# A change to a kernel

A Trainium2 kernel in raw Bass. Each change is traced through the code before it is run; then its result is given, and at the end why.

## The inputs

From the reference program:

~~~python
D_MODEL = 1024
BATCH = 1
SEQ = 256
DEPTH = 4
N_MIXERS = 3
N_A = (DEPTH + 2) // 3
N_B = (DEPTH + 1) // 3
N_C = DEPTH // 3
EPS = 1e-6
GM_CHUNK = 128
GM_GROUPS = 8
GM_INNER = 2 * D_MODEL
GM_GROUP_DIM = GM_INNER // GM_GROUPS
MLA_HEADS = 8
MLA_Q_RANK = D_MODEL // 4
MLA_KV_RANK = D_MODEL // 8
MLA_NOPE = 128
MLA_ROPE = 64
MLA_V = 128
ROPE_THETA = 10000.0
ATTN_BLOCK = 128
HG_HEADS = 8
HG_DK = 128
HG_DV = D_MODEL // HG_HEADS
HG_CHUNK = 64
FF_DIM = 2816
CONV_W = 3
DEPTH_2 = 2
D_MIX = D_MODEL
GROUP_DIM = 64
W_A = D_MIX // 4
W_SSD = D_MIX // 2
W_CONF = D_MIX - W_A - W_SSD
A_CONV = 3
SSD_HEAD_DIM = 64
SSD_HEADS = W_SSD // SSD_HEAD_DIM
SSD_GROUPS = 2
SSD_STATE = 128
SSD_CONV = 4
SSD_CHUNK = 128
SSD_XBC = W_SSD + 2 * SSD_GROUPS * SSD_STATE
CONF_KERNEL = 31
IN_COLS = 3 * W_A + W_SSD + SSD_XBC + SSD_HEADS + 2 * W_CONF
D_FF = ((8 * D_MODEL // 3 + 127) // 128) * 128
N_EXPERTS = 8
TOP_K = 2
D_FF_EXPERT = 7 * D_MODEL // 2
MOE_BLOCK = 128
EPS_2 = 1e-5
def setup_inputs(seed=0):
    out = dict(first_inputs(seed))
    for name, value in second_inputs(seed + 1).items():
        if name != "x":
            out[name + "_2"] = value
    return out
def setup_inputs(seed=0):
    import zlib
    import numpy as np
    out = dict(_drawn_inputs(seed))
    spreads = {}
    factors = {'conf_ln_g_2': 3.507,
     'conf_ln_b_2': 4.223,
     'norm_final_2': 8.125,
     'mla_q_norm_g': 3.006,
     'ssd_norm_w_2': 3.172,
     'norm_ffn_2': 2.934}
    for name, (base, spread) in spreads.items():
        noise = np.random.default_rng([zlib.crc32(name.encode()), seed]).standard_normal(out[name].shape)
        drawn = base * np.exp(spread * noise) if base else spread * noise
        out[name] = __import__('jax').numpy.asarray(drawn.astype(out[name].dtype))
    for name, factor in factors.items():
        out[name] = (out[name] * factor).astype(out[name].dtype)
    return out
~~~

## The kernel

This version passes the check below. Parts that the changes do not touch are left out, as marked.

~~~python
from contextlib import ExitStack
import concourse.bass as bass
from concourse import mybir
import numpy as np
F32 = mybir.dt.float32
I32 = mybir.dt.int32
ALU = mybir.AluOpType
ACT = mybir.ActivationFunctionType
AX_X = mybir.AxisListType.X
P = 128
TOK = 256
D = 1024
KD = D // P
DEPTH, DEPTH_2 = 4, 2
EPS, EPS_2 = 1e-6, 1e-5
FF = 2816
KF = FF // P
# ... lines 18 to 39 left out
UP_CHUNKS = [(4, 512), (4, 512), (4, 512), (2, 256)]
UP_SLOTS, DOWN_SLOTS = 14, 7
SLOTS = UP_SLOTS + DOWN_SLOTS
SLOT = 4096
# ... lines 44 to 52 left out
LEVELS = [128, 64, 32, 16, 8, 4, 2, 1]
NEG = -1e30
RING = 4
SLAB_TILES = 16
ADA_TILES = 6 * D // P
# ... lines 58 to 63 stand in the diff
    "mla_a": (2, 16), "mla_qb": (2, 12), "mla_kvb": (1, 16), "mla_o": (4, 16),
    "hg_in": (16, 16), "hg_o": (4, 16), "ff_up": (KF, 16), "ff_down": (9, 16), "ff_last": (4, KF // 2),
    "hy_in": (11, 16), "hy_out": (4, 16), "sw_up": (KF, 16), "sw_down": (9, 16), "sw_last": (4, KF // 2),
}
def expert_order():
    yield 0, 0
    for group in GROUPS:
        for c in range(len(UP_CHUNKS)):
            for r in group:
                if r:
                    yield r, c
                elif c + 1 < len(UP_CHUNKS):
# ... lines 76 to 80 left out
class ExpertCounts:
    def __init__(self):
# ... lines 83 to 85 left out
        for step in [None] + list(expert_order()) + ["end"]:
            if step not in (None, "end"):
# ... lines 88 to 90 left out
                if c != "down":
                    self.made[step], self.parts[step] = made, parts
                    self.bank_made[step] = [bank.get(u, 0) for u in range(units_of(r))]
# ... lines 94 to 97 left out
            jobs = {None: [("gather", 0)], "end": [("scatter", LAST_BATCH)]}.get(step) or SIDE.get(step, [])
            for kind, which in jobs:
                banks = {"gather": [6, 7][:(units_of(which) + 1) // 2], "flip": [6], "scatter": [7, 6, 7, 6]}[kind]
                for part, b in enumerate(banks):
                    self.number[kind, which, part] = n
                    self.needs[kind, which, part] = held.get(b, 0)
# ... lines 104 to 106 left out
def program_order(stages):
    out = []
    for kind, i in stages:
        if kind == "gmlp":
            out += [("gm_in", i // 3), ("gm_out", i // 3)]
        elif kind == "mla":
            out += [("mla_a", 0), ("mla_qb", 0), ("mla_kvb", 0), ("mla_o", 0)]
        elif kind == "hgrn":
            out += [("hg_in", 0), ("hg_o", 0)]
        elif kind == "ffn":
            out += [("ff_up", i), ("ff_down", i), ("ff_last", i)]
        elif kind == "hybrid":
            out += [("hy_in", i), ("hy_out", i)]
        elif kind == "swiglu":
# ... lines 121 to 124 left out
STAGES = [("ada", 0), ("gmlp", 0), ("ffn", 0), ("mla", 1), ("ffn", 1), ("hgrn", 2), ("ffn", 2),
          ("gmlp", 3), ("ffn", 3), ("final_1", 0),
          ("hybrid", 0), ("swiglu", 0), ("hybrid", 1), ("moe", 1), ("final_2", 0)]
def column_layout():
    at, n = {}, 0
    for name, cols in [
        ("ada_b", DEPTH * 48), ("mix_g", DEPTH * KD), ("ffn_g", DEPTH * KD),
        ("gm_ln_g", 2 * KG), ("gm_ln_b", 2 * KG), ("q_norm", 2), ("kv_norm", 1), ("hg_lb", DEPTH * KD),
        ("hg_norm", 1), ("ff_conv", DEPTH * KF * 8), ("final_g", KD), ("norm_mix_2", 2 * KD),
# ... lines 134 to 142 left out
CONST = {"ident": 0, "ones": P, "mean": 3 * P, "tri": 4 * P, "mask": 5 * P, "neg": 13 * P, "sel": 14 * P,
# ... lines 144 to 148 left out
VEC_FIRST = DEPTH * 48 + DEPTH * KD
PAIRS = KF // 2
# ... lines 151 to 157 stand in the diff
GM_SEVENS = range(3, GM_GROUPS + 1)
def up_banks(m):
# ... lines 160 to 162 left out
class Count:
    def __init__(self, sem):
        self.sem = sem
# ... lines 166 to 172 left out
    def wait(self, eng, n=1):
        self.seen[eng] = self.seen.get(eng, 0) + n
        eng.wait_ge(self.sem, self.seen[eng])
    def now(self, eng):
        return self.seen.get(eng, 0)
    def skip(self, eng, n):
        self.seen[eng] = self.seen.get(eng, 0) + n
def build(nc, ins, out, stages=STAGES):
    order = program_order(stages)
    first_slab, n = {}, 0
    for sec in order:
        first_slab[sec] = n
        n += SLABS[sec[0]][0]
    with ExitStack() as ctx:
        def sb(name, shape, dt=F32):
            return ctx.enter_context(nc.sbuf_tensor(name, shape, dt))
        def sem(name):
            return ctx.enter_context(nc.semaphore(name))
        ring = sb("ring", [P, RING, SLAB_TILES * P])
# ... lines 192 to 198 left out
        S = sb("S", [P, 2, TOK])
# ... lines 200 to 205 left out
        first_slot = sb("first_slot", [P, SLOT])
# ... lines 207 to 209 left out
        mod = sb("mod", [P, DEPTH * 48])
        cact = sb("cact", [P, D])
# ... lines 212 to 238 left out
        spatial_ready = sem("spatial_ready")
# ... lines 240 to 245 stand in the diff
        pe_done = Count(sem("pe_done"))
# ... lines 247 to 317 left out
        def norm_of(kind, i):
# ... lines 319 to 323 left out
            m = i * 48 + (24 if kind == "ffn" else 0)
            return fresh, m, COL["ffn_g" if kind == "ffn" else "mix_g"] + i * KD, m + KD, m + 2 * KD
        def early(kind, i):
            return kind in ("gmlp", "ffn", "mla", "hgrn", "hybrid", "swiglu") and (kind, i) != ("gmlp", 0)
        def run(do):
            for kind, i in stages:
                if kind == "final_1":
                    do["two_norms"]()
                elif kind != "ada" and (kind, i) != ("hybrid", 0):
                    do["norm"](kind, i)
                if not kind.startswith("final"):
# ... lines 335 to 347 stand in the diff
        hy_l = B[:, 24:36, :].rearrange("p a c -> p (a c)").rearrange("p (h c) -> p h c", h=SSD_HEADS)
# ... lines 349 to 368 left out
        last_out = first_slab[("hy_out", 1)]
        pair_free = [max((b - last_out) % RING for b in (2 * q, 2 * q + 1)) + 1 for q in range(2)]
        ring_order = sorted(range(2), key=lambda q: pair_free[q])
        slot_of = [first_slot[:, :], flat_a[:, KE * P:KE * P + SLOT], HT[:, :, :].rearrange("p a t -> p (a t)"),
# ... lines 373 to 388 left out
        A4 = A[:, 0:KF, :].rearrange("p (k j) (t c) -> p k j t c", j=2, t=2)
# ... lines 390 to 392 left out
        assert counts.slots == RANKS * SLOTS
# ... lines 394 to 414 left out
        def slots_before(r, c):
            if isinstance(r, int):
                return counts.slot[r, c]
            return r * SLOTS + (UP_SLOTS if c == "down" else sum(n for n, _ in UP_CHUNKS[:c]))
# ... lines 419 to 430 left out
        h_total = KD * sum(kind not in ("ada", "final_1", "moe") for kind, _ in stages)
        block = ctx.enter_context(nc.Block())
        def bank_uses(name):
            n = SLABS[name][0]
            who = {"gm_in": "act", "mla_a": "act", "mla_qb": "act", "mla_kvb": "act", "hg_in": "act"}.get(name, "dve")
            banks = {"gm_out": 4, "ff_down": 3, "ff_last": 1, "sw_down": 3, "sw_last": 1, "mla_qb": 6}.get(name, n)
            return banks, who
        before, total = {}, dict(freed)
# ... lines 439 to 453 left out
        def _(sp):
# ... lines 455 to 458 left out
            first_pairs = ins["w_ada"][0:ADA_FIRST].rearrange("(q k) p c -> k p q c", q=2)
# ... lines 460 to 469 left out
            for name, use in order:
                n, tiles = SLABS[name]
                g0 = first_slab[(name, use)]
# ... lines 473 to 478 stand in the diff
                    sp.dma_start(dtw[:, :], ins["w_dt"][use]).then_inc(dt_ready, 16)
# ... lines 480 to 506 left out
            def slots(r, c, e):
                at = slots_before(r, c)
                first, count = (UP_SLOTS, DOWN_SLOTS) if c == "down" else (sum(n for n, _ in UP_CHUNKS[:c]), UP_CHUNKS[c][0])
                for j in range(count):
# ... lines 511 to 514 left out
                    elif at + j >= BUFFERS:
                        sp.wait_ge(moe_used, at + (j - BUFFERS + 1))
                    elif at + j == 0:
                        continue
                    elif at + j == 4:
                        sp.wait_ge(slab_done, last_out + 1)
                    elif at + j == 5:
                        sp.wait_ge(slab_done, last_out + pair_free[ring_order[0]])
                    elif at + j == 6:
                        sp.wait_ge(slab_done, slabs_before_moe)
                    elif at + j == 7:
# ... lines 526 to 550 left out
                sp.dma_start(out[:, 2 * m:2 * m + 2, :], H[:, 2 * m:2 * m + 2, :]).then_inc(out_done, 16)
            sp.wait_ge(out_done, 64)
# ... lines 553 to 572 stand in the diff
            def slab_wait(g, r=0):
# ... lines 574 to 577 left out
            def bank_wait(sec, m, r=0):
                _, who = bank_uses(sec[0])
# ... lines 580 to 594 left out
            def first_product(sec, shifted, sums):
                g0 = first_slab[sec]
# ... lines 597 to 613 left out
            def gemm(sec, slabs=None, behind=lambda: None):
                g0 = first_slab[sec]
                count = slabs or SLABS[sec[0]][0]
                for t in range(1, min(4, count)):
# ... lines 618 to 623 left out
                s = min(4, count)
                rounds = (count - s) // 4
# ... lines 626 to 632 left out
                for t in range(s, count):
# ... lines 634 to 636 left out
            def gemm_deep(sec, src, kt, per_tile, tile_wait):
                g0 = first_slab[sec]
# ... lines 639 to 656 left out
            def sevens(g, banks, sums, values, summed, lo, hi, count, wait_values, by_token=False):
# ... lines 658 to 663 left out
                for n, (bank, at, stationary, kind, moving) in enumerate(jobs):
                    if n == 2 and wait_values:
                        values_summed.wait(pe)
                    elif n == 3:
                        weights_summed.wait(pe)
                    for k in range(lo, hi):
                        a, b = stationary[:, kind, k - lo, :], moving(k)
                        last = mm(bank[:, at * P:(at + 1) * P], b if by_token else a, a if by_token else b,
                                  start=(n in (0, 2) and k == 0), stop=(n in (6, 5) and k == count - 1))
                last.then_inc(slab_done, 1)
            def gemm_seven(sec, part_wait):
                g0 = first_slab[sec]
# ... lines 676 to 683 left out
            def gemm_up(sec):
                g0 = first_slab[sec]
                for t in range(1, KF):
# ... lines 687 to 689 left out
                    if t in UP_SEVENS[sec]:
                        sevens(g, up_banks(t), up_s[t % 2], H4, lambda n, k: up_t[:, n, k, :], 0, KD // 2, KD // 2, t == UP_SEVENS[sec][0])
                    elif t == 1:
# ... lines 693 to 695 left out
            def gemm_last(sec, src, before_banks):
                g0 = first_slab[sec]
                pe.wait_ge(free_dve, before_banks)
                for j in range(2):
                    for part in range(2):
                        g = g0 + 2 * j + part
                        slab_wait(g)
                        for k in range(PAIRS):
                            kk = part * PAIRS + k
                            last = mm(ps[2 + j][:, 0:TOK], ring[:, g % RING, k * P:(k + 1) * P], src[:, kk, :],
                                      start=(kk == 0), stop=(kk == KF - 1))
                        last.then_inc(slab_done, 1)
            def gemm_out(sec, src, tile_wait=None):
                g0 = first_slab[sec]
                for m in range(4):
                    slab_wait(g0 + m)
                    if tile_wait is None and m == 0:
                        banks_back(sec)
                    elif tile_wait is not None:
                        pe.wait_ge(free_act, before[sec]["act"] - 3 + m)
                    for j in range(2):
                        bank = ps[7][:, 0:TOK] if m == 3 and j else ps[m][:, j * TOK:(j + 1) * TOK]
                        for k in range(KD):
                            if tile_wait is not None and m == 0 and j == 0:
# ... lines 720 to 749 left out
            def norm(kind, i):
                _, shift, _, _, _ = norm_of(kind, i)
                if kind == "moe":
                    return
                if early(kind, i):
                    first_product(first_section(kind, i), shift is not None, summed)
# ... lines 756 to 759 left out
                elif kind == "final_2":
# ... lines 761 to 769 left out
            def gmlp(i):
                j = i // 3
                sec, g0 = ("gm_in", j), first_slab[("gm_in", j)]
                if i == 0:
                    banks_back(sec)
                    for k in range(KD):
                        for n, (lo, _) in enumerate(FIRST_PARTS):
# ... lines 777 to 836 left out
                g0 = first_slab[("gm_out", j)]
# ... lines 838 to 852 left out
            def ffn(i):
                gemm_up(("ff_up", i))
                gemm_seven(("ff_down", i), lambda lo, hi: g_ready.wait(pe, 2 * (hi - lo)))
                gemm_last(("ff_last", i), A, before[("ff_down", i)]["dve"] + 1)
            def swiglu(_):
                gemm_up(("sw_up", 0))
                plain = UP_SEVENS["sw_up", 0][0]
# ... lines 860 to 865 left out
            def mla(i):
                sec, g0 = ("mla_a", 0), first_slab[("mla_a", 0)]
# ... lines 868 to 872 left out
                for s in range(2):
                    g = first_slab[sec] + s
# ... lines 875 to 893 left out
                g = first_slab[sec]
# ... lines 895 to 932 left out
                pe.wait_ge(free_act, before[("mla_o", 0)]["act"] - 4)
# ... lines 934 to 936 left out
                pe.wait_ge(free_act, before[("mla_o", 0)]["act"])
# ... lines 938 to 944 left out
                gemm_out(("mla_o", 0), B[:, 40:48, :], lambda k: head_copied.wait(pe) if k >= HEADS - 2 else None)
            def hgrn(i):
                sec, g0 = ("hg_in", 0), first_slab[("hg_in", 0)]
# ... lines 948 to 1001 left out
                for p in range(16):
# ... lines 1003 to 1005 left out
                    elif p == 12:
                        outputs()
                    elif p == 13:
# ... lines 1009 to 1012 left out
                gemm_out(("hg_o", 0), B[:, 32:40, :], product_wait)
            def hybrid(i):
                sec, g0 = ("hy_in", i), first_slab[("hy_in", i)]
# ... lines 1016 to 1131 left out
            def moe(_):
# ... lines 1133 to 1251 left out
                def down(r):
# ... lines 1253 to 1258 left out
                    elif y_bank_free[r]:
                        pe.wait_ge(y_done, 4 * y_bank_free[r])
                    for q in range(DOWN_SLOTS):
# ... lines 1262 to 1267 left out
                        for i in range(4):
                            if halves and i == 0:
                                pe.wait_ge(half_ready, r * 16 + (16 - 16 * RANKS))
                            elif halves and i == 2:
                                slot_ready(r, n)
                            f = 4 * q + i
                            for u in range(nu):
                                for g in range(4):
                                    bank, col = (bank0 + u, 0) if loop else (bank0 + u // 2, (u % 2) * TOK)
                                    last = mm(ps[bank][g * UNIT:(g + 1) * UNIT, col:col + TOK], hidden_t(r, f, u),
                                              slot[:, i * D + g * TOK:i * D + (g + 1) * TOK],
# ... lines 1279 to 1303 left out
            run({"norm": norm, "two_norms": two_norms, "ada": lambda _: None, "gmlp": gmlp, "ffn": ffn, "mla": mla, "hgrn": hgrn,
                 "hybrid": hybrid, "swiglu": swiglu, "moe": moe})
        @block.scalar
        def _(act):
# ... lines 1308 to 1313 left out
            def evac(sec, func, dst):
                g0 = first_slab[sec]
                count = SLABS[sec[0]][0]
                y0_made.wait(act)
                af(dst(0), first, func).then_inc(free_act, 1)
                for t in range(1, min(4, count)):
# ... lines 1320 to 1322 left out
                rounds = count // 4 - 1
# ... lines 1324 to 1331 left out
                for t in range(s, count):
# ... lines 1333 to 1336 left out
            def tiles(buf, m0=0):
                return lambda m: buf[:, bass.ds(m * 2 + m0, 2), :].rearrange("p a t -> p (a t)")
            def norm(kind, i):
                _, shift, _, _, _ = norm_of(kind, i)
# ... lines 1341 to 1344 left out
                af(small[:, 24:26], ps[{"moe": 5, "final_2": 3}.get(kind, 6)][:, 0:2], ACT.Sqrt, bias=eps[:, 0:1] if shift is not None else eps[:, 1:2])\
                    .then_inc(root_done.tick(), 1)
                if (kind, i) == ("gmlp", 0):
                    dve_act.wait(act)
                    for k in range(KD):
                        act.wait_ge(ada_used, 2 * k + 2)
# ... lines 1351 to 1356 left out
                elif shift is not None:
# ... lines 1358 to 1366 left out
            def ada(_):
# ... lines 1368 to 1372 left out
            def gmlp(i):
                j = i // 3
                g0 = first_slab[("gm_in", j)]
# ... lines 1376 to 1407 left out
            def ffn(i):
                sec = ("ff_up", i)
                g0 = first_slab[sec]
                f0 = before[sec]["dve"]
                for m in range(KF):
                    seven = m in UP_SEVENS[sec]
# ... lines 1414 to 1416 left out
                    elif m:
# ... lines 1418 to 1423 left out
                    for half in range(2):
                        c = COL["ff_conv"] + i * KF * 8 + m * 8 + half * 4
# ... lines 1426 to 1437 left out
            def swiglu(_):
                g0 = first_slab[("sw_up", 0)]
                y0_made.wait(act)
                af(C[:, 0, 0, :], S[:, 0, :], ACT.Silu).then_inc(silu_done.sem, 1)
                for m in range(1, KF):
                    if m in UP_SEVENS["sw_up", 0]:
# ... lines 1444 to 1449 left out
            def mla(_):
                g0 = first_slab[("mla_a", 0)]
# ... lines 1452 to 1465 left out
                g = first_slab[("mla_qb", 0)]
                for m in range(6):
# ... lines 1468 to 1477 left out
                    if m == 2:
                        latent_summed.wait(act)
                        af(small[:, 24:26], ps[6][:, 0:2], ACT.Sqrt, bias=eps[:, 0:1], scale=D / Q_RANK)
                        af(small[:, 26:28], ps[6][:, 2:4], ACT.Sqrt, bias=eps[:, 0:1], scale=D / KV_RANK)\
                            .then_inc(latent_root.tick(), 1)
                latent_scales.wait(act)
                g = first_slab[("mla_kvb", 0)]
# ... lines 1485 to 1510 left out
            def hgrn(_):
                dve_act.wait(act)
                af(lbs[:, 0:4, :], lbs[:, 0:4, :], ACT.Exp).then_inc(act_done.tick(), 1)
                g0 = first_slab[("hg_in", 0)]
# ... lines 1515 to 1591 left out
            def hybrid(i):
                sec, g0 = ("hy_in", i), first_slab[("hy_in", i)]
# ... lines 1594 to 1631 left out
                af(small[:, 24:28], ps[4][:, 0:4], ACT.Sqrt, bias=eps[:, 1:2], scale=D / 256)\
# ... lines 1633 to 1636 left out
                af(small[:, 28:30], ps[7][:, 0:2], ACT.Sqrt, bias=eps[:, 1:2], scale=D / W_CONF)\
# ... lines 1638 to 1643 left out
            def moe(_):
# ... lines 1645 to 1689 left out
            run({"norm": norm, "two_norms": two_norms, "ada": ada, "gmlp": gmlp, "ffn": ffn, "mla": mla, "hgrn": hgrn,
                 "hybrid": hybrid, "swiglu": swiglu, "moe": moe})
# ... lines 1692 to 1697 stand in the diff
            def wide(ap, n):
                return ap.rearrange("p (o t) -> p o t", o=1).to_broadcast([P, n, TOK])
# ... lines 1700 to 1718 left out
            def u_tiles(nxt, k, n):
                for t in range(k, k + n):
                    if nxt[0] == "final_1":
                        col = V("norm_mix_2", t)
                    else:
                        _, shift, gain, _, _ = norm_of(*nxt)
                        col = acol[:, t:t + 1] if shift is not None else vec[:, gain + t:gain + t + 1]
                    ins = ts(U[:, t, 0:TOK], X[:, t, :], col, None, ALU.mult)
                ins.then_inc(u_ready.tick(), 1)
            def next_columns(nxt):
                _, shift, gain, scale, _ = norm_of(*nxt)
                if shift is not None:
# ... lines 1731 to 1749 left out
            def gm_weight_sums(j, n):
                g = first_slab["gm_out", j] + n
# ... lines 1752 to 1754 left out
            def weight_sums(sec, n):
                lo, hi = PAIR_PARTS[n % 3]
                g = first_slab[sec] + n
# ... lines 1758 to 1760 left out
            def up_weight_sums(sec, m):
                if m in UP_SEVENS[sec]:
                    g = first_slab[sec] + m
                    dve.wait_ge(slab_done, g - 1)
                    sums_of_weights(g, up_s[m % 2], KD // 2)
            def up_value_sums(sec, m):
                if m == 1 and UP_SEVENS[sec]:
                    dve.wait_ge(slab_done, first_slab[sec] + 2)
# ... lines 1769 to 1786 left out
            def up_together(sec, m, first, second):
                dve.wait_ge(slab_done, first_slab[sec] + m + 1)
# ... lines 1789 to 1791 left out
            def residual(sec, per_bank, gated, nxt, between=lambda m: None, gain=None, seven=None, pairs=UP_PAIRS):
                g0 = first_slab[sec]
# ... lines 1794 to 1797 left out
                elif seven:
                    g1 = first_slab[seven]
# ... lines 1800 to 1810 left out
                ahead = nxt[0] in ("final_1", "moe") or early(*nxt)
                for m in range(3):
                    between(m)
# ... lines 1814 to 1819 left out
                    if gain is not None:
# ... lines 1821 to 1827 left out
                between(3)
# ... lines 1829 to 1835 left out
                if gain is not None:
# ... lines 1837 to 1848 left out
                if gain is not None:
# ... lines 1850 to 1854 left out
            def first_values(sec, shifted):
                step(nc.vector.tensor_copy(R[:, :], ps[6][:, TOK:512]))
                dve.wait_ge(slab_done, first_slab[sec] + 1)
# ... lines 1858 to 1867 left out
            def norm(kind, i):
# ... lines 1869 to 1871 left out
                if shift is not None:
                    if not early(kind, i):
                        stt(out=acol[:, :], in0=mod[:, scale:scale + KD], scalar=1.0, in1=vec[:, gain:gain + KD],
                            op0=ALU.add, op1=ALU.mult)
                    if gate < ADA_FIRST or gate >= ADA_TILES // 2:
# ... lines 1877 to 1882 left out
                for k in range(KD):
                    to = T if shift is not None else H
                    if early(kind, i):
                        ins = tt(to[:, k, :], U[:, k, 0:TOK], ps[6][:, TOK:512], ALU.mult)
                    else:
                        col = acol[:, k:k + 1] if shift is not None else vec[:, gain + k:gain + k + 1]
                        ins = stt(out=to[:, k, :], in0=X[:, k, :], scalar=col, in1=ps[6][:, TOK:512],
                                  op0=ALU.mult, op1=ALU.mult)
                    if shift is not None:
# ... lines 1892 to 1894 left out
                if early(kind, i):
                    first_values(first_section(kind, i), shift is not None)
# ... lines 1897 to 1911 left out
            def ada_tile(w, n):
# ... lines 1913 to 1921 stand in the diff
            def ada(_):
# ... lines 1923 to 1930 left out
                for k in range(KD):
                    dve.wait_ge(ada_first[k], 16)
                    for q in range(2):
                        ada_tile(B[:, 8 * k + 4 * q:8 * k + 4 * q + 4, :].rearrange("p a t -> p (a t)"), q * KD + k)\
                            .then_inc(ada_used, 1)
# ... lines 1936 to 1942 left out
            def value_slabs(j):
                g0, f0, first = first_slab["gm_in", j], before["gm_in", j]["act"], GM_SEVENS[0]
                sums_of_weights(g0 + first, gm_s[first % 2], KD // 2)
# ... lines 1946 to 1951 stand in the diff
                    v = v_tok[:, :, (m - 1) * TOK:m * TOK]
# ... lines 1953 to 1957 left out
            def gmlp(i):
# ... lines 1959 to 1961 left out
                if i == 0:
                    for n in range(ADA_FIRST, ADA_FIRST + 4):
                        ada_next(n)
# ... lines 1965 to 1967 left out
                if i == 0:
                    for n in range(ADA_FIRST + 4, ADA_FIRST + 8):
                        ada_next(n)
# ... lines 1971 to 1976 stand in the diff
                step(ts(small[:, 16:18], small[:, 16:18], 1.0 / GM_INNER, None, ALU.mult))
# ... lines 1978 to 1980 left out
                for t in range(2):
                    ins = stt(out=T[:, :, :].rearrange("p a t -> p (a t)"), in0=v_tok[:, t, :], scalar=1.0,
                              in1=v_tok[:, t, :], op0=ALU.mult, op1=ALU.mult, accum_out=small[:, 18 + t:19 + t])
# ... lines 1984 to 1989 stand in the diff
                        ins = stt(out=sv_row[:, 2 * g + d, :], in0=ps[4 + g // 4][:, (g % 4) * P:(g % 4 + 1) * P],
# ... lines 1991 to 1995 left out
                if i == 0:
                    ada_bias(ADA_FIRST, ADA_FIRST + 8)
                    gate_columns(ADA_FIRST)
# ... lines 1999 to 2004 stand in the diff
                            row = sv_row[:, 2 * g + d:2 * g + d + 1, :].to_broadcast([P, 2, P])
                            ins = stt(out=B[:, 16 + 2 * g + d, :].rearrange("p (c t) -> p c t", c=2),
                                      in0=ps[6 + g % 2][:, 2 * d * P:2 * (d + 1) * P].rearrange("p (c t) -> p c t", c=2),
                                      scalar=V("gm_ln_g", j * KG + 2 * g + d), in1=row, op0=ALU.mult, op1=ALU.add)
# ... lines 2009 to 2014 stand in the diff
                    if i and q == 1:
# ... lines 2016 to 2021 stand in the diff
                        sums_of_values(A4[:, 4:8], gm_t[1])
                    if i == 0:
                        ada_next(ADA_FIRST + 12 + 2 * q)
# ... lines 2025 to 2030 stand in the diff
                    if i == 0 and m < 3:
                        for n in range(ADA_FIRST + 20 + 4 * m, ADA_FIRST + 24 + 4 * m):
                            ada_next(n)
                        if m == 2:
                            ada_bias(ADA_FIRST + 8, ADA_TILES)
                residual(("gm_out", j), 2, True, ("ffn", i), between, seven=("gm_out", j) if i else None)
# ... lines 2037 to 2050 left out
            def ffn(i):
                sec = ("ff_up", i)
                def taps(m):
                    seven = m in UP_SEVENS[sec]
# ... lines 2055 to 2058 left out
                    dve.wait_ge(act_conv, i * KF + m + 1)
                    for d in (1, 2):
                        for half in range(2):
                            c = COL["ff_conv"] + i * KF * 8 + m * 8 + half * 4
# ... lines 2063 to 2065 left out
                        if d == 1:
                            ins.then_inc(conv_step, 1)
                            dve.wait_ge(conv_step, i * KF + m + 1)
# ... lines 2069 to 2077 left out
                n = (i + 1) * ADA_TILES
                def made(count):
                    dve.wait_ge(g_ready.sem, i * KF + count)
                for m in range(KF):
                    if m in UP_SEVENS[sec]:
# ... lines 2083 to 2086 left out
                    if m:
                        product(m - 1)
# ... lines 2089 to 2096 stand in the diff
                silu_done.skip(dve, KF)
                value_sums(2, made)
                def between(m):
# ... lines 2100 to 2112 stand in the diff
            def swiglu(_):
                s0 = silu_done.now(dve)
                plain = UP_SEVENS["sw_up", 0][0]
# ... lines 2116 to 2122 left out
                def made(n):
                    dve.wait_ge(free_dve, before[("sw_up", 0)]["dve"] + plain)
                    dve.wait_ge(g_ready.sem, DEPTH * KF + n - plain)
                for m in range(KF):
# ... lines 2127 to 2132 left out
                    elif m == KF - 2:
                        weight_sums(("sw_down", 0), 0)
                    product(m)
                silu_done.skip(dve, KF)
                value_sums(2, made)
                def between(m):
                    for n in ((1, 2, 3, 4), (5, 6, 7), (8,), ())[m]:
                        weight_sums(("sw_down", 0), n)
                residual(("sw_down", 0), 4, False, ("hybrid", 1), between, seven=("sw_last", 0))
# ... lines 2142 to 2147 stand in the diff
                tt(B[:, 3, :], A[:, 3, :], c, ALU.mult)
                step(tt(B[:, 4, :], A[:, 4, :], s, ALU.mult))
# ... lines 2150 to 2154 left out
                step(nc.vector.reciprocal(small[:, 24:28], small[:, 24:28]))
                ts(small[:, 24:26], small[:, 24:26], ATT_SCALE, None, ALU.mult)
# ... lines 2157 to 2162 stand in the diff
                tt(B[:, 16:20, :], B[:, 16:20, :], B[:, 20:24, :], ALU.add).then_inc(turned_q.tick(), 1)
                key_spread.wait(dve)
                step(nc.vector.tensor_copy(R[:, :], ps[6][:, TOK:512]))
                for b in range(4):
                    keys_made.wait(dve)
# ... lines 2168 to 2173 stand in the diff
                    for t, lo in enumerate((0, TOK)):
                        stt(out=s_[:, lo:lo + P], in0=b[:, lo:lo + P], scalar=small[:, 24 + t:25 + t], in1=negm,
# ... lines 2176 to 2187 left out
                top(1)
                for h in range(HEADS):
# ... lines 2190 to 2196 stand in the diff
                step(tt(lbs[:, 4:6, :], src[:, 0:2, :], src[:, 2:4, :], ALU.max))
                step(tt(lbs[:, 4, :], lbs[:, 4, :], lbs[:, 5, :], ALU.max))
# ... lines 2199 to 2206 left out
                f0, g0 = before[("hg_in", 0)]["act"], first_slab[("hg_in", 0)]
# ... lines 2208 to 2237 left out
                def differences(n):
                    left, right, mid = level_halves(bc, LEVELS[n])
                    to_left, to_right, _ = level_halves(hg_e[n % 3].rearrange("p a c -> p (a c)"), LEVELS[n])
# ... lines 2241 to 2244 left out
                def decayed(n):
                    left, right, _ = level_halves(hg_e[n % 3].rearrange("p a c -> p (a c)"), LEVELS[n])
# ... lines 2247 to 2264 left out
                for n in range(len(LEVELS)):
                    decayed(n)
                    if n == 0:
                        take(-1)
# ... lines 2269 to 2279 stand in the diff
                        .then_inc(dve_pe.tick(), 1)
# ... lines 2281 to 2286 left out
                def finish(b):
# ... lines 2288 to 2304 stand in the diff
                tap = [0]
# ... lines 2306 to 2415 left out
                for k in range(2):
                    ins = stt(out=A[:, 2 + k, :], in0=ps[5][:, 0:TOK], scalar=-float(D // W_CONF), in1=A[:, 2 + k, :],
# ... lines 2418 to 2445 left out
                residual(("hy_out", i), 1, False, ("moe", 1) if i else ("swiglu", 0))
            def moe(_):
# ... lines 2448 to 2539 left out
                for c, (r, _) in enumerate(MORE):
# ... lines 2541 to 2548 left out
                count = con[:, CONST["nth"]:CONST["nth"] + nm]
                step(tt(hot, outer(nth, nm), inner(count, nm), ALU.is_equal))
# ... lines 2551 to 2570 left out
                def mult(r, c):
# ... lines 2572 to 2575 left out
                    for u in range(nu):
                        if loop:
                            dve.wait_ge(h_turned, made_before(r, c - 1) + (u + 1) if c else made_before(r, 0))
                        elif counts.bank_made[r, c][u]:
# ... lines 2580 to 2601 left out
                def side(step):
                    for kind, which in SIDE.get(step, []):
# ... lines 2604 to 2608 left out
                        elif kind == "flip":
# ... lines 2610 to 2647 left out
            run({"norm": norm, "two_norms": two_norms, "ada": ada, "gmlp": gmlp, "ffn": ffn, "mla": mla, "hgrn": hgrn,
# ... lines 2649 to 2678 left out
def lay_out(v):
# ... lines 2680 to 2683 left out
    a["w_ada"] = f["ada_w"].transpose(0, 2, 1).reshape(DEPTH * ADA_TILES, P, D)
    a["c_rows"] = np.broadcast_to(f["c"].reshape(1, D), (P, D))
# ... lines 2686 to 2702 left out
    a["w_ff_up"] = np.concatenate([sevened(pairs(gate_and_value(w)), UP_SEVENS["ff_up", i])
                                   for i, w in enumerate(f["ff_w_up"])])
    a["w_ff_down"] = np.concatenate([in_sevens(w) for w in f["ff_w_down"]])
    a["w_ff_last"] = np.concatenate([deep(w, KF // 2)[12:] for w in f["ff_w_down"]])
# ... lines 2707 to 2712 left out
    a["w_dt"] = np.stack([np.concatenate([w[:, 2304:2312], zeros(D, UNIT - SSD_HEADS)], 1).reshape(KD, P, UNIT)
                          .transpose(1, 0, 2).reshape(P, KD * UNIT) for w in f["w_in_2"]])
    a["w_hy_out"] = np.concatenate([pairs(w) for w in f["w_out_2"]])
    a["w_sw_up"] = sevened(pairs(gate_and_value(np.concatenate([f["ffn_w_gate_2"][0], f["ffn_w_up_2"][0]], 1))),
                           UP_SEVENS["sw_up", 0])
    a["w_sw_down"] = in_sevens(f["ffn_w_down_2"][0])
    a["w_sw_last"] = deep(f["ffn_w_down_2"][0], KF // 2)[12:]
# ... lines 2720 to 2727 left out
    wide = w[:, :3072].reshape(EXPERTS, 3, 4, 8, UNIT, D).transpose(0, 1, 3, 2, 4, 5).reshape(EXPERTS, 3072, D)
    rest = w[:, 3072:].reshape(EXPERTS, 4, 4, UNIT, D).transpose(0, 2, 1, 3, 4).reshape(EXPERTS, 512, D)
    a["w_moe_down"] = np.concatenate([wide, rest], 1).reshape(EXPERTS * DOWN_SLOTS, 4, P, D).transpose(0, 2, 1, 3)\
# ... lines 2731 to 2733 left out
    def taps(w, b, tiles):
        rows = [w] if b is None else [w, b[None]]
# ... lines 2736 to 2740 left out
    for w, b in zip(f["ff_conv_w"], f["ff_conv_b"]):
        w = np.concatenate([w, b[None]]).reshape(4, 2, KF, P).transpose(3, 2, 1, 0)
        ff.append(w.reshape(P, KF * 8))
# ... lines 2744 to 2762 left out
    assert [(n, COL[n]) for n in vectors] == list(COL.items())
# ... lines 2764 to 2790 left out
    ins = {k: nc.dram_tensor(k, x.shape, _mybir.dt.from_np(x.dtype), kind="ExternalInput").ap()
           for k, x in arrays.items()}
# ... lines 2793 to 2797 left out
~~~

## The check

Each version is built for the chip and then run in the instruction-level simulator with its race detector on. The run must end, and the outputs must be finite and agree with the reference within bounds. A version can fail by a data race, a semaphore race, a deadlock, NaN or inf, wrong values, a read of memory that it has not written, or a refusal by the build. The simulator fills memory that was never written with NaN and refuses most reads of bytes that still belong to an earlier tile.

## Change 1, to the kernel above

~~~diff
--- before.py
+++ after.py
@@ -58,6 +58,7 @@
 ADA_FIRST = 16
 ADA_RING = 4
 ADA_DEEP = 8
+ADA_MIXER = ADA_TILES // 2
 FIRST_PARTS = [(0, 2), (2, 4), (4, 6), (6, 7), (7, 8)]
 SLABS = {
     "gm_in": (2 * GM_INNER // 256, 16), "gm_out": (8, 16),
@@ -151,7 +152,7 @@
 PAIR_PARTS = [(0, 4), (4, 8), (8, PAIRS)]
 UP_SEVENS = {("sw_up", 0): range(3, KF), ("ff_up", DEPTH - 1): [m for m in range(3, 18) if m % 4 != 2]}
 for layer in range(DEPTH - 1):
-    UP_SEVENS["ff_up", layer] = (4, 7, 10, 13, 16)
+    UP_SEVENS["ff_up", layer] = range(3, 20, 2)
 UP_PAIRS = [(2, 3), (4, 7), (5, 6), (0, 1)]
 GM_PAIRS = [(4, 5), (6, 7), (0, 1)]
 GM_PARTS = [(0, 4), (4, 8)]
@@ -240,6 +241,7 @@
         positions_ready = sem("positions_ready")
         ada_first = [sem(f"ada_first{k}") for k in range(KD)]
         ada_ready = [sem(f"ada_ready{n}") for n in range(ADA_DEEP)]
+        ada_mixer_ready = [sem(f"ada_mixer_ready{n}") for n in range(ADA_RING)]
         ada_used = sem("ada_used")
         out_done = sem("out_done")
         slab_done = sem("slab_done")
@@ -335,13 +337,19 @@
                     do[kind](i)
         ada_early = [A[:, 16 + 4 * n:20 + 4 * n, :].rearrange("p a t -> p (a t)") for n in range(ADA_RING)]
         ada_late = [B[:, 4 * n:4 * n + 4, :].rearrange("p a t -> p (a t)") for n in range(ADA_DEEP)]
-        ADA_LATE = ADA_TILES - ADA_FIRST
-        def ada_place(q):
-            if q < ADA_LATE:
-                return ada_early[q % ADA_RING], ada_ready[q % ADA_RING], 16 * (q // ADA_RING + 1)
-            b = (q - ADA_LATE) % ADA_DEEP
-            early = ADA_LATE // ADA_RING if b < ADA_RING else 0
-            return ada_late[b], ada_ready[b], 16 * (early + (q - ADA_LATE) // ADA_DEEP + 1)
+        ada_mixer = [first_slot[:, D * n:D * (n + 1)] for n in range(ADA_RING)]
+        ada_places, ada_loads, ada_users = {}, {}, {}
+        for tile in range(ADA_FIRST, DEPTH * ADA_TILES):
+            layer, t = divmod(tile, ADA_TILES)
+            if layer == 0:
+                b, buf, ready = ("early", tile % ADA_RING), ada_early[tile % ADA_RING], ada_ready[tile % ADA_RING]
+            elif t < ADA_MIXER:
+                b, buf, ready = ("late", t % ADA_DEEP), ada_late[t % ADA_DEEP], ada_ready[t % ADA_DEEP]
+            else:
+                b, buf, ready = ("mixer", t % ADA_RING), ada_mixer[t % ADA_RING], ada_mixer_ready[t % ADA_RING]
+            ada_loads[ready] = ada_loads.get(ready, 0) + 1
+            ada_places[tile] = buf, ready, 16 * ada_loads[ready], ada_users.get(b)
+            ada_users[b] = tile
         hg_e = [B[:, 24 + 8 * n:32 + 8 * n, :] for n in range(3)]
         att = B[:, 48:60, :].rearrange("p a c -> p (a c)").rearrange("p (h r c) -> p h r c", h=HEADS, r=3)
         att_t = B[:, 48:60, :].rearrange("p a c -> p (a c)").rearrange("p (h c) -> p h c", h=HEADS)
@@ -473,6 +481,7 @@
                 src = ins["w_" + name]
                 s = 0
                 if (name, use) == ("hy_in", 1):
+                    sp.wait_ge(ada_used, DEPTH * ADA_TILES)
                     sp.dma_start(slot_of[0], ins["w_moe_up"][0]).then_inc(moe_ready[0], 16)
                 if name == "hy_in":
                     sp.wait_ge(slab_done, g0 - RING)
@@ -553,20 +562,16 @@
         @block.gpsimd
         def _(pool):
             pool.wait_ge(slab_done, RING)
-            for q in range(ADA_LATE):
-                if q >= ADA_RING:
-                    pool.wait_ge(ada_used, ADA_FIRST + q - ADA_RING + 1)
-                buf, ready, _ = ada_place(q)
-                pool.dma_start(buf, ins["w_ada"][ADA_FIRST + q]).then_inc(ready, 16)
-            for i in range(DEPTH - 1):
-                pool.wait_ge(slab_done, first_slab[("ff_up", i)])
-                pool.wait_ge(ada_used, (i + 1) * ADA_TILES)
-                for n in range(ADA_TILES):
-                    q = ADA_LATE + i * ADA_TILES + n
-                    if n >= ADA_DEEP:
-                        pool.wait_ge(ada_used, ADA_FIRST + q - ADA_DEEP + 1)
-                    buf, ready, _ = ada_place(q)
-                    pool.dma_start(buf, ins["w_ada"][ADA_FIRST + q]).then_inc(ready, 16)
+            for n in range(ADA_FIRST, DEPTH * ADA_TILES):
+                buf, ready, _, user = ada_places[n]
+                layer, t = divmod(n, ADA_TILES)
+                if layer and t == 0:
+                    pool.wait_ge(slab_done, first_slab[("ff_up", layer - 1)])
+                if layer and t in (0, ADA_MIXER):
+                    pool.wait_ge(ada_used, n)
+                elif user is not None:
+                    pool.wait_ge(ada_used, user + 1)
+                pool.dma_start(buf, ins["w_ada"][n]).then_inc(ready, 16)
         @block.tensor
         def _(pe):
             mm = nc.tensor.matmul
@@ -1692,6 +1697,7 @@
         @block.vector
         def _(dve):
             tt, ts, stt = nc.vector.tensor_tensor, nc.vector.tensor_scalar, nc.vector.scalar_tensor_tensor
+            mixer_tiles = [0] * DEPTH
             def step(ins):
                 ins.then_inc(dve_step.tick(), 1)
                 dve_step.own(dve)
@@ -1913,9 +1919,16 @@
                 return stt(out=w, in0=w, scalar=1.0, in1=cact[:, :], op0=ALU.mult, op1=ALU.mult,
                            accum_out=mod[:, n:n + 1])
             def ada_next(n):
-                buf, ready, count = ada_place(n - ADA_FIRST)
+                buf, ready, count, _ = ada_places[n]
                 dve.wait_ge(ready, count)
                 ada_tile(buf, n).then_inc(ada_used, 1)
+            def ada_mixer_tiles(layer, n):
+                for _ in range(n):
+                    ada_next(layer * ADA_TILES + ADA_MIXER + mixer_tiles[layer])
+                    mixer_tiles[layer] += 1
+            def ada_mixer_bias(layer):
+                assert mixer_tiles[layer] == ADA_TILES - ADA_MIXER
+                ada_bias(layer * ADA_TILES + ADA_MIXER, (layer + 1) * ADA_TILES)
             def ada_bias(lo, hi):
                 dve.wait_ge(ada_used, hi)
                 step(tt(mod[:, lo:hi], mod[:, lo:hi], V("ada_b", lo, hi - lo), ALU.add))
@@ -1946,6 +1959,7 @@
                 dve.wait_ge(slab_done, g0 + 2)
                 sums_of_values(H4, up_t)
                 sums_of_weights(g0 + first + 1, gm_s[(first + 1) % 2], KD // 2)
+                ada_mixer_tiles(3, 4)
                 dve.wait_ge(free_act, f0 + 1)
                 for m in GM_SEVENS:
                     dve.wait_ge(slab_done, g0 + m + 1)
@@ -1971,6 +1985,8 @@
                     dve.wait_ge(vec_rest, 16)
                 else:
                     value_slabs(j)
+                if i:
+                    ada_mixer_tiles(i, 2)
                 dve.wait_ge(free_act, f0 + GM_GROUPS + 1)
                 step(nc.vector.tensor_reduce(small[:, 16:18], small[:, 0:16].rearrange("p (t m) -> p t m", t=2),
                                              AX_X, ALU.add))
@@ -1984,6 +2000,8 @@
                     if t == 0:
                         step(ins)
                 ins.then_inc(dve_act.tick(), 1)
+                if i:
+                    ada_mixer_tiles(i, 3)
                 pe_done.wait(dve)
                 for g in range(GM_GROUPS):
                     for d in range(2):
@@ -1999,6 +2017,8 @@
                     for n in range(ADA_FIRST + 8, ADA_FIRST + 12):
                         ada_next(n)
                 for q in range(4):
+                    if i and q < 2:
+                        ada_mixer_tiles(i, 2 + q)
                     for g in range(2 * q, 2 * q + 2):
                         pe_done.wait(dve)
                         for d in range(2):
@@ -2009,6 +2029,8 @@
                         ins.then_inc(sv_free.tick(), 1)
                     sv_free.own(dve)
                     for m in range(2 * q, 2 * q + 2):
+                        if i and m == KD - 1:
+                            ada_mixer_tiles(i, 4)
                         dve.wait_ge(free_act, f0 + GM_GROUPS + m + 1)
                         tt(A[:, 2 * m:2 * m + 2, :], A[:, 2 * m:2 * m + 2, :], B[:, 16 + 2 * m:18 + 2 * m, :], ALU.mult)\
                             .then_inc(y_made.tick(), 1)
@@ -2016,6 +2038,7 @@
                         dve.wait_ge(y_made.sem, y_made.made)
                         sums_of_values(A4[:, 0:4], gm_t[0])
                         gm_weight_sums(j, 0)
+                        ada_mixer_tiles(i, 2)
                         gm_weight_sums(j, 1)
                     elif i and q == 3:
                         dve.wait_ge(y_made.sem, y_made.made)
@@ -2025,6 +2048,8 @@
                         ada_next(ADA_FIRST + 13 + 2 * q)
                 if i == 0:
                     dve.wait_ge(con_rest, 16)
+                else:
+                    ada_mixer_bias(i)
                 def between(m):
                     for n in ((2, 3), (4, 5), (), ())[m] if i else ():
                         gm_weight_sums(j, n)
@@ -2089,8 +2114,7 @@
                     if m == KF - 2:
                         weight_sums(("ff_down", i), 0)
                     if i + 1 < DEPTH and 0 < m < KF - 1:
-                        ada_next(n + 2 * m - 2)
-                        ada_next(n + 2 * m - 1)
+                        ada_next(n + m - 1)
                     if m in (8, 16):
                         value_sums(m // 8 - 1, made)
                 product(KF - 1)
@@ -2100,13 +2124,15 @@
                     sums = ((1, 2, 3, 4), (5, 6, 7), (8,), ())[m]
                     for k in sums:
                         if i + 1 < DEPTH and m < 2 and k == sums[-1]:
-                            for t in range(n + 40 + 4 * m, n + 44 + 4 * m):
+                            for t in range(n + KF - 2 + 2 * m, n + KF + 2 * m):
                                 ada_next(t)
                             if m == 1:
-                                ada_bias(n, n + ADA_TILES)
+                                ada_bias(n, n + ADA_MIXER)
                         weight_sums(("ff_down", i), k)
                     if i == 0 and m == 3:
                         rope_angles()
+                    if i + 1 < DEPTH and m == 3:
+                        ada_mixer_tiles(i + 1, (1, 4, 4)[i])
                 last = i == DEPTH - 1
                 nxt = ("final_1", 0) if last else (["gmlp", "mla", "hgrn"][(i + 1) % 3], i + 1)
                 residual(("ff_down", i), 4, True, nxt, between, COL["final_g"] if last else None, ("ff_last", i))
@@ -2142,6 +2168,7 @@
             def mla(_):
                 s, c = B[:, 60, :], B[:, 61, :]
                 tt(B[:, 0:2, :], S[:, :, :], S[:, :, :], ALU.mult).then_inc(latent_squared.tick(), 1)
+                ada_mixer_tiles(1, 4)
                 act_done.wait(dve)
                 a0 = before[("mla_a", 0)]["act"]
                 dve.wait_ge(free_act, a0 + 2)
@@ -2157,6 +2184,7 @@
                 diagonals(dg[:, :, :], 2, small[:, 26:28]).then_inc(latent_scales.tick(), 1)
                 latent_scales.own(dve)
                 q0 = before[("mla_qb", 0)]["act"]
+                ada_mixer_tiles(1, 3)
                 dve.wait_ge(free_act, q0 + 2)
                 tt(B[:, 16:20, :], B[:, 16:20, :], wide(c, 4), ALU.mult)
                 step(tt(B[:, 20:24, :], B[:, 20:24, :], wide(s, 4), ALU.mult))
@@ -2168,6 +2196,7 @@
                     tt(A[:, 8 + 2 * b:10 + 2 * b, :], ps[b][:, :].rearrange("p (a t) -> p a t", a=2),
                        wide(R[:, :], 2), ALU.mult).then_inc(free_dve, 1)
                 pe_done.skip(dve, 4)
+                ada_mixer_tiles(1, 2)
                 def top(h):
                     scores_made.wait(dve)
                     s_, o, b = soft[h % 3], 8 * (h % 3), ps[h % 3]
@@ -2190,7 +2219,12 @@
                     divide(h)
                     if h + 2 < HEADS:
                         top(h + 2)
-                residual(("mla_o", 0), 1, True, ("ffn", 1))
+                def between(m):
+                    if m < 3:
+                        ada_mixer_tiles(1, (7, 4, 3)[m])
+                    if m == 2:
+                        ada_mixer_bias(1)
+                residual(("mla_o", 0), 1, True, ("ffn", 1), between)
             def hgrn(_):
                 lb = lbs[:, 0:4, :]
                 src = vec[:, COL["hg_lb"]:COL["hg_lb"] + DEPTH * KD].rearrange("p (d k) -> p d k", d=DEPTH)
@@ -2269,11 +2303,15 @@
                     elif n <= 3:
                         pe_done.skip(dve, 1)
                     else:
+                        if n == 4:
+                            ada_mixer_tiles(2, 2)
                         take(n - 1)
                     if n + 2 < len(LEVELS):
                         differences(n + 2)
+                ada_mixer_tiles(2, 2)
                 take(len(LEVELS) - 1)
                 pe_done.skip(dve, 4)
+                ada_mixer_tiles(2, 4)
                 for b in range(4):
                     hg_squared.wait(dve)
                     nc.vector.tensor_copy(B[:, 2 * b:2 * b + 2, :].rearrange("p a t -> p (a t)"), ps[4 + b][:, :])\
@@ -2288,17 +2326,24 @@
                     act_done.wait(dve)
                     tt(B[:, 32 + 2 * b:34 + 2 * b, :], B[:, 2 * b:2 * b + 2, :], B[:, 16 + 2 * b:18 + 2 * b, :], ALU.mult)\
                         .then_inc(y_made.tick(), 1)
+                ada_mixer_tiles(2, 1)
                 dve.wait_ge(free_act, f0 + 15)
                 for b in range(3):
                     gate(b)
                 hg_gated.own(dve)
+                ada_mixer_tiles(2, 1)
                 for b in range(3):
                     finish(b)
                 dve.wait_ge(free_act, f0 + 16)
                 gate(3)
                 hg_gated.own(dve)
                 finish(3)
-                residual(("hg_o", 0), 1, True, ("ffn", 2))
+                def between(m):
+                    if m < 3:
+                        ada_mixer_tiles(2, (4, 3, 3)[m])
+                    if m == 2:
+                        ada_mixer_bias(2)
+                residual(("hg_o", 0), 1, True, ("ffn", 2), between)
             def hybrid(i):
                 sec, g0 = ("hy_in", i), first_slab[("hy_in", i)]
                 a0, d0 = before[sec]["act"], before[sec]["dve"]
~~~

### Trace

**Step 1. The diff, hunk by hunk.**
- `ADA_MIXER = ADA_TILES // 2` = 24, with `ADA_TILES` = 48.
- `UP_SEVENS["ff_up", 0..2]` goes from (4,7,10,13,16) to 3,5,...,19.
- Four semaphores `ada_mixer_ready` are added.
- `ada_place` becomes the table `ada_places`. Layers 1 to 3 send tiles t<24 to `ada_late` (B rows 0..31) and t≥24 to `ada_mixer` (four 1024-column quarters of `first_slot`).
- SP waits `ada_used` ≥ 192 before it loads `slot_of[0]`.
- The Pool queue gets one loop over tiles 16..191.
- Vector gets `ada_next` through the table, `ada_mixer_tiles`, `ada_mixer_bias`, and calls in `value_slabs`, `gmlp`, `mla` and `hgrn`. `ffn` takes one tile per trip, not two. Two residuals gain a `between`.

**Step 2. Is every tile consumed once, in numerical order?** Waits of the form `ada_used >= user + 1` need this.
- Layer 0: 16 tiles in `ada`, then 4+4+4, then 2 per q for four q (28..35), then 4 for each m<3 (36..47). Total 48.
- `ffn(0)`, n=48: m=1 takes tile 48, m=10 takes 57, m=20 takes 67. `between(0)` takes range(68,70) and `between(1)` takes range(70,72). That is 24 tiles, and `ada_bias(48, 72)` follows. `between(3)` takes tile 72.
- `mla`: 1+4+3+2+(7+4+3) = 24, ending at 95.
- `hgrn`: 4 from `ffn(1)`, 2 at n==4 only, then 2, 4, 1, 1 and 4+3+3, which is 24, ending at 143.
- `gmlp(3)`: 4 from `ffn(2)`, 4 in `value_slabs` (above its m loop), 2, 3, then 2 at q=0, 3 at q=1, 2 in the `q == 1` branch and 4 at m=7, which is 24, ending at 191.

The assert in `ada_mixer_bias` holds three times, and from tile 16 on order equals number.

**Step 3. Ready counts.** Early tiles give `ada_ready[0..3]` 8 loads each, so tile 48 waits for 16·9 = 144 on `ada_ready[0]`, while tile 52 waits for 16 on `ada_ready[4]`. Could loads of two buffers be in flight on one semaphore? Tile 48 is issued after `pool.wait_ge(ada_used, 48)`, so all early loads had landed and been read. Tiles 49..51 follow that wait on the same queue. Tile 56 has user 48 and waits for 49. Within a semaphore each load is issued only after the preceding load has been consumed. This meets the Trainium skill's DMA page, which wants one semaphore per in-flight slot and the full increment awaited.

**Step 4. Mixer ring.** Tile 72 is issued at `ada_used` ≥ 72. Tiles 73..75 have no user and use untouched quarters. Tile 76 has user 72 and waits for 73. Tile 95 has user 91 and waits for 92. In layer 2, tile 120 waits for 120, and 121 has user 93, already passed. The increment rides on the `stt` that reads and overwrites the buffer, so the next load cannot overlap it. `first_slot` is [P, 4096] and 4·1024 fits exactly.

**Step 5. Who else touches `first_slot`?** The printed other owner is `slot_of[0]`, loaded at `("hy_in", 1)`. This load must not meet mixer tiles. The new `sp.wait_ge(ada_used, DEPTH * ADA_TILES)` needs 192, which is exactly the final total. Does SP stall the slabs that lead to 192? The count ends inside `gmlp(3)`, whose slabs come earlier in `order`. No cycle forms. Any alias made in left-out lines is not visible.

**Step 6. Can Pool and Vector deadlock?** Pool waits only on `slab_done` and `ada_used`. At tile 96 it needs `slab_done` ≥ first slab of `("ff_up", 1)` and `ada_used` ≥ 96. The latter comes in `mla`'s `between(2)`, which waits only on loads already permitted. `ffn(1)` asks for tile 96 afterwards, at m=1, and `slab_done` reaches the threshold when the mixer's slabs end. Tile 168 needs 168, reached at `between(1)` of `ffn(2)`, before `between(3)` asks for it. No waiting cycle exists here.

**Step 7. Are B rows 0..31 safe?** Late loads still start behind the same `slab_done` threshold and are all consumed by `between(1)` of that `ffn`. None reaches into a mixer.

**Step 8. Is `mod` complete before it is read?** `norm_of` gives the mixer columns m..m+23 and ffn columns m+24..m+47. The first half is biased in the preceding `ffn` at `between(1)`, as the full set was. The second half is biased before `residual` in `gmlp(3)`, and at `between(2)` in `mla` and `hgrn`. Would `next_columns` for `("ffn", i)` run earlier? `gmlp(0)` goes through the same `residual`, non-seven and gated, also followed by `ffn`, and finishes `ada_bias(24, 48)` at its own `between(2)`. The exact line is left out, but that printed order constrains it to the same point unless the code branches on `per_bank`. `ada_bias` first waits `ada_used` ≥ hi, so the accumulated columns are complete. That wait matters, since the Trainium skill's Vector page says the DRAIN after every DVE op does not make a same-engine read after write safe. `step` then covers the bias add.

**Step 9. All new sevens are odd, so `up_s[m % 2]` is always `up_s[1]`. Is it overwritten while TensorE reads?** `up_weight_sums` waits `slab_done` ≥ g−1, meaning slabs through g−2 are complete. The prior user of `up_s[1]` is slab g−2. For m=5 the wait is g0+4, and slab 3 raised the count to g0+4. For m=19 slab 17 is done likewise. The reuse is closed by this line. Distance-two reuse also occurs in layer 3 (5 then 7).

**Step 10. Seven/plain transitions and the first seven.** PE waits `values_summed` at `t == UP_SEVENS[sec][0]`, now 3, and Vector makes the sums at m=1, before sevens are needed. `sevened(..., UP_SEVENS["ff_up", i])` lays out weights from the same table, so host and kernel agree. `up_banks` and the bank waits are left out. The layer-3 set has 5,6,7 as seven, plain, seven. The residue pattern 3,4,5 in that role is new, though its halves 7→8 and 12→13 were in the old set. No printed line is violated.

**Step 11. Neighbours and operands.** Added ops write a dead tile in place and a column of `mod`, reading `cact`. All are SBUF operands starting at partition 0. No existing wait is removed from `mla`, `hgrn` or `gmlp`; the additions sit between ops whose own waits remain. Every printed user of `ada_place` is replaced. `cact` must now live through `gmlp(3)`; its printed definition is a tensor of its own and no printed line rewrites it.

**Step 12. Weighing.** No fault follows from the printed lines. The riskiest new access is the mixer ring in `first_slot`, closed against itself by `pool.wait_ge(ada_used, user + 1)` and against the expert load by the SP wait for 192. Next is the reuse of `up_s[1]`, closed by `dve.wait_ge(slab_done, g - 1)`. Residual risk lies in unseen bank logic for the new seven pattern and in unseen aliases. The forecast is that the version passes.

Verdict before the run: it passes the check (chance of passing: 80 in 100).

### Result

The version passed the check. It also gave the right result on a Trainium2 chip.

## Why change 1 passed

A near version failed with a data race:

~~~text
RaceCondition: Single-core race (core 0)
WRITE(ring) without proper synchronization with prior op READ(ring) which is PE instruction #6188, but this WRITE is only synchronized with PE instructions through #6183. The current op is SDMA packets on HWDGE queue of SP (qSPDynamicHW) engines 0,1,2,3,4,5,6,7,8,9,10,11,12,13,14,15 (#308 on engine 0).
Prior Instruction I-9857 :  PE Matmult out=[dt.float32@ps2_set:[[512, 128], [1, 256]]] in=[dt.float32@B_set+6144:[[16384, 128], [1, 256]], dt.float32@ring_set:[[8192, 128], [1, 128]]] start_tensor_calc=False stop_tensor_calc=False tile_size=(128, 128) tile_position=(0, 0) 
[cut]
~~~

From that version to this one:

~~~diff
--- before.py
+++ after.py
@@ -340,8 +340,8 @@
         ada_mixer = [first_slot[:, D * n:D * (n + 1)] for n in range(ADA_RING)]
         ada_places, ada_loads, ada_users = {}, {}, {}
-        for n in range(ADA_FIRST, DEPTH * ADA_TILES):
-            layer, t = divmod(n, ADA_TILES)
+        for tile in range(ADA_FIRST, DEPTH * ADA_TILES):
+            layer, t = divmod(tile, ADA_TILES)
             if layer == 0:
-                b, buf, ready = ("early", n % ADA_RING), ada_early[n % ADA_RING], ada_ready[n % ADA_RING]
+                b, buf, ready = ("early", tile % ADA_RING), ada_early[tile % ADA_RING], ada_ready[tile % ADA_RING]
             elif t < ADA_MIXER:
                 b, buf, ready = ("late", t % ADA_DEEP), ada_late[t % ADA_DEEP], ada_ready[t % ADA_DEEP]
@@ -349,6 +349,6 @@
                 b, buf, ready = ("mixer", t % ADA_RING), ada_mixer[t % ADA_RING], ada_mixer_ready[t % ADA_RING]
             ada_loads[ready] = ada_loads.get(ready, 0) + 1
-            ada_places[n] = buf, ready, 16 * ada_loads[ready], ada_users.get(b)
-            ada_users[b] = n
+            ada_places[tile] = buf, ready, 16 * ada_loads[ready], ada_users.get(b)
+            ada_users[b] = tile
         hg_e = [B[:, 24 + 8 * n:32 + 8 * n, :] for n in range(3)]
         att = B[:, 48:60, :].rearrange("p a c -> p (a c)").rearrange("p (h r c) -> p h r c", h=HEADS, r=3)
~~~

The place where it could most easily break is a Python name. `build` counts all slabs in its own local `n` (`first_slab, n = {}, 0`, then `n += SLABS[sec[0]][0]`). The printed sizes give 282. The new table loop stands in the same function body, and it uses `tile`, so `n` survives.

The near version wrote `for n in range(ADA_FIRST, DEPTH * ADA_TILES)`, which leaves `n` at 191. The line that reads `n` afterwards is left out. It is likely the one that sets `slabs_before_moe`, used in `sp.wait_ge(slab_done, slabs_before_moe)` for slot 6.

With `last_out` = 278, slot 5 waits for 280 and goes to ring buffers 2 and 3. Slot 6 goes to buffers 0 and 1 and needs 282. A wait for 191 is already met. The write would then be ordered only up to slab count 280, while `hy_out` slab 280, m=2, still reads buffer 0. The message fits: an SP write of `ring`, a PE matmul into `ps2` reading `ring` at offset 0, and synchronisation reaching only #6183 against #6188. The only differing lines are the renames.

The deciding rule comes from the code: a `for` target rebinds its function's local name, while a comprehension's does not.

The trace in hindsight. Steps 2 to 6 carried the verdict: tiles run in order from 16 to 191, the mixer ring waits for its last user, and SP waits for 192. The recount agrees throughout. The trace did not ask whether the new table loop reuses a name of `build`, which is where the near version broke, so one real risk was left unexamined. Step 8 rested on left-out lines for the moment the columns are read, step 10 on left-out bank logic, and steps 5 and 12 on unseen aliases. The simulator pass settles those doubts for the checked run, and the chip run gave the right result as well.

To carry over. When a change adds a plain `for` loop at the body level of a long builder function, check that its target does not rebind a counter that later wait thresholds are computed from.
